# A change to a kernel

A Trainium2 kernel in Tile. Each change is traced through the code before it is run; then its result is given, and at the end why.

## The inputs

From the reference program:

~~~python
D_MODEL = 1024
BATCH = 1
SEQ = 512
DEPTH = 2
HEAD_DIM = 64
A_Q_HEADS = 8
A_KV_HEADS = 2
A_BLOCK = 128
WINDOW = 128
ROPE_THETA = 10000.0
B_HEADS = 8
GRID_W = 64
NA_MAX_KH = 8
NA_KW = 16
NA_QBLOCK_W = 16
NA_SPAN_W = 2 * NA_KW
A_Q_DIM = A_Q_HEADS * HEAD_DIM
A_KV_DIM = A_KV_HEADS * HEAD_DIM
B_DIM = B_HEADS * HEAD_DIM
ATTN_IN = A_Q_DIM + 2 * A_KV_DIM + 3 * B_DIM
ATTN_OUT = A_Q_DIM + B_DIM
SSM_D_INNER = 2 * D_MODEL
SSM_HEAD_DIM = 64
SSM_HEADS = SSM_D_INNER // SSM_HEAD_DIM
SSM_GROUPS = 8
SSM_STATE = 128
SSM_CONV = 5
SSM_CHUNK = 128
SSM_CONV_DIM = SSM_D_INNER + 2 * SSM_GROUPS * SSM_STATE
SSM_IN = SSM_D_INNER + SSM_CONV_DIM + 2 * SSM_HEADS
D_FF = 4 * D_MODEL
DN_ALPHA = (2 * DEPTH) ** 0.25
DN_BETA = (8 * DEPTH) ** -0.25
LN_EPS = 1e-5
RMS_EPS = 1e-5
NEG_INF = -1e30
N_ATTN_LAYERS = (DEPTH + 1) // 2
N_SSM_LAYERS = DEPTH // 2
kernel_name = "hybrid_window_natten_ssd_encoder"
_drawn_inputs = setup_inputs
def setup_inputs(seed: int = 0) -> dict:
    key = jax.random.key(seed)
    ks = jax.random.split(key, 20)
    f32 = jnp.float32
    nrm = lambda k, shp, sc: jax.random.normal(k, shp, f32) * sc
    dt0 = jnp.exp(jax.random.uniform(ks[9], (N_SSM_LAYERS, 2 * SSM_HEADS), f32,
                                     jnp.log(1e-3), jnp.log(1e-1)))
    return {
        "x": nrm(ks[0], (BATCH, SEQ, D_MODEL), 1.0),
        "attn_w_in": nrm(ks[1], (N_ATTN_LAYERS, D_MODEL, ATTN_IN), D_MODEL ** -0.5),
        "attn_sink": nrm(ks[2], (N_ATTN_LAYERS, A_Q_HEADS), 1.0),
        "attn_rpb": nrm(ks[3], (N_ATTN_LAYERS, B_HEADS, 2 * NA_MAX_KH - 1, 2 * NA_KW - 1), 0.1),
        "attn_w_out": nrm(ks[4], (N_ATTN_LAYERS, ATTN_OUT, D_MODEL), ATTN_OUT ** -0.5 * DN_BETA),
        "ssm_w_in": nrm(ks[5], (N_SSM_LAYERS, D_MODEL, SSM_IN), D_MODEL ** -0.5),
        "ssm_conv_w": nrm(ks[6], (N_SSM_LAYERS, SSM_CONV, SSM_CONV_DIM), SSM_CONV ** -0.5),
        "ssm_conv_b": nrm(ks[7], (N_SSM_LAYERS, SSM_CONV_DIM), 0.02),
        "ssm_dt_bias": dt0 + jnp.log(-jnp.expm1(-dt0)),
        "ssm_A_log": jnp.log(jax.random.uniform(ks[10], (N_SSM_LAYERS, 2, SSM_HEADS), f32, 1.0, 16.0)),
        "ssm_D": 1.0 + nrm(ks[11], (N_SSM_LAYERS, SSM_HEADS), 0.05),
        "ssm_norm_w": 1.0 + nrm(ks[12], (N_SSM_LAYERS, SSM_D_INNER), 0.05),
        "ssm_w_out": nrm(ks[13], (N_SSM_LAYERS, SSM_D_INNER, D_MODEL), SSM_D_INNER ** -0.5 * DN_BETA),
        "mlp_w1": nrm(ks[14], (DEPTH, D_MODEL, D_FF), D_MODEL ** -0.5),
        "mlp_w2": nrm(ks[15], (DEPTH, D_FF, D_MODEL), D_FF ** -0.5 * DN_BETA),
        "ln1_g": 1.0 + nrm(ks[16], (DEPTH, D_MODEL), 0.05),
        "ln1_b": nrm(ks[17], (DEPTH, D_MODEL), 0.02),
        "ln2_g": 1.0 + nrm(ks[18], (DEPTH, D_MODEL), 0.05),
        "ln2_b": nrm(ks[19], (DEPTH, D_MODEL), 0.02),
    }
def setup_inputs(seed=0):
    import zlib
    import numpy as np
    out = dict(_drawn_inputs(seed))
    spreads = {}
    factors = {'attn_sink': 8.0,
     'attn_rpb': 8.0,
     'ssm_conv_b': 5.224,
     'ssm_D': 6.158,
     'ssm_norm_w': 3.328}
    for name, (base, spread) in spreads.items():
        noise = np.random.default_rng([zlib.crc32(name.encode()), seed]).standard_normal(out[name].shape)
        drawn = base * np.exp(spread * noise) if base else spread * noise
        out[name] = __import__('jax').numpy.asarray(drawn.astype(out[name].dtype))
    for name, factor in factors.items():
        out[name] = (out[name] * factor).astype(out[name].dtype)
    return out
~~~

## The kernel

This version passes the check below. Parts that the changes do not touch are left out, as marked.

~~~python
from contextlib import ExitStack
import numpy as np
import concourse.bass as bass
import concourse.tile as tile
from concourse import mybir
from concourse._compat import with_exitstack
F32 = mybir.dt.float32
F32R = mybir.dt.float32r
AF = mybir.ActivationFunctionType
ALU = mybir.AluOpType
PSUM = bass.MemoryType.PSUM
DRAM = bass.MemoryType.DRAM
P = 128
T = 512
D = 1024
NT = T // P
KD = D // P
# ... lines 18 to 23 left out
G = 8
# ... lines 25 to 33 left out
class Weights:
# ... lines 35 to 42 left out
        self.at = 0
    def prepare(self, after=(), between=None):
# ... lines 45 to 52 left out
        raw = pool.tile([P, 1024], F32, name="w_raw")
# ... lines 54 to 71 left out
    def pop(self):
        return self.ready.pop(0) if self.ready else self.next()
    def next(self, after=()):
        while len(self.ready) < self.ahead + 1 and self.at < len(self.sources):
            self.prepare(after)
        return self.ready.pop(0)
# ... lines 78 to 87 left out
def tile_encoder_trunk(ctx: ExitStack, tc: tile.TileContext, a: dict, out: bass.AP, stop=None):
    nc = tc.nc
    PE, ACT, DVE, POOL = nc.tensor, nc.scalar, nc.vector, nc.gpsimd
    const = ctx.enter_context(tc.tile_pool(name="const", bufs=1))
# ... lines 92 to 105 left out
    def bc(ap, shape):
        return ap.broadcast_to(shape)
# ... lines 108 to 130 left out
    with tc.tile_pool(name="xload", bufs=KD) as xload:
# ... lines 132 to 156 left out
    ac_tok = const.tile([P, NT, 64], F32)
    wdec = const.tile([P, NT, 64], F32)
# ... lines 159 to 169 left out
        PE.matmul(ps, lhs_h, rhs_h, start=first, stop=False)
        PE.matmul(ps, lhs_h, rhs_l, start=False, stop=False)
        PE.matmul(ps, lhs_l, rhs_h, start=False, stop=last)
    def project(ps, chunk, xh, xl, cols=slice(0, T), m=P):
# ... lines 174 to 183 left out
    def run(steps):
        for _ in steps:
            pass
    def split_out(src, hi, lo):
        ACT.activation(hi, src, AF.Copy)
        return DVE.tensor_tensor(lo, src, hi.bitcast(F32), op=ALU.subtract)
    def sweep_lead(yh, yl, banks, chunks, n, first=0):
# ... lines 191 to 202 left out
    class Main:
# ... lines 204 to 222 left out
        def sweep(self, yh, yl, scale_res, finish=None, begun=None, within=None, between=None):
            n = len(yh)
            for hf in range(2):
# ... lines 226 to 236 left out
                for t in range(NT):
# ... lines 238 to 243 left out
                    for p in range(pieces):
# ... lines 245 to 255 left out
                        if scale_res:
                            self.drained = DVE.scalar_tensor_tensor(r[:, pc], r[:, pc], ALPHA, ps,
                                                     op0=ALU.mult, op1=ALU.add)
                        else:
                            DVE.tensor_tensor(r[:, pc], r[:, pc], ps, op=ALU.add)
                        if finish is not None:
                            if hf == 0 and t == 0:
                                self.stats = self.lnp.tile([P, NT, 6], F32, name="stats")
                            if hf == 0:
# ... lines 265 to 267 left out
                    if finish is not None and hf == 1:
                        DVE.tensor_copy(stats[:, 0, :], self.stats[:, t, :])
                        self.norm(t, stats)
# ... lines 271 to 273 left out
        def norm(self, t, stats):
# ... lines 275 to 278 left out
            DVE.tensor_scalar(ve, mv[:, 1:2], LN_EPS, None, op0=ALU.add)
            DVE.tensor_scalar(neg, mv[:, 0:1], -1.0, None, op0=ALU.mult)
            rstd = self.tmp.tile([P, 1], F32, name="rstd")
            POOL.tensor_tensor(rstd, ve, half, op=ALU.pow)
            halves = [slice(hf * 512, hf * 512 + 512) for hf in range(2)]
            us = [self.tmp.tile([P, 512], F32, name="ln_u") for _ in halves]
            for u, cols in zip(us, halves):
                DVE.scalar_tensor_tensor(u, self.res[t][:, cols], neg, self.g[:, cols],
                                         op0=ALU.add, op1=ALU.mult)
            for u, cols in zip(us, halves):
                self.last = DVE.scalar_tensor_tensor(self.res[t][:, cols], u, rstd, self.b[:, cols],
                                                     op0=ALU.mult, op1=ALU.add),
        def new_xT(self):
            self.xT = self.x_slots.hi(), self.x_slots.lo()
        def transpose(self, t):
            ts = slice(t * P, t * P + P)
            for kk in range(KD // 4):
                ks = slice(kk * 4, kk * 4 + 4)
                ps = self.bank("t")
                for j in range(4):
                    k = kk * 4 + j
                    PE.transpose(ps[:, j * P:j * P + P], self.res[t][:, k * P:k * P + P], ident)
                ps_v = ps.rearrange("p (j t) -> p j t", j=4)
                self.turned = split_out(ps_v, self.xT[0][:, ks, ts], self.xT[1][:, ks, ts]),
        def first_tiles(self, n, m=P, then=None):
            xh, xl = rows_of(self.xT[0]), rows_of(self.xT[1])
            chunks = [weights.next(self.last) for i in range(n)]
            banks = [mm_bank() for _ in range(n)]
            ms = m if isinstance(m, tuple) else (m,) * n
            for hf in range(2):
                for i in range(n):
                    project(banks[i], chunks[i], xh, xl, slice(hf * 256, hf * 256 + 256), ms[i])
                    if hf == 0 and i in (1, 2):
                        self.transpose(i + 1)
                    if hf == 1 and then is not None:
                        then(i, banks)
            return banks
        def mlp(self, layer, ends):
            xh, xl = rows_of(self.xT[0]), rows_of(self.xT[1])
            hh, hl = rows_of(self.h_slots.hi()), rows_of(self.h_slots.lo())
            def act(ps, i):
# ... lines 320 to 323 left out
                DVE.tensor_tensor(s, r, r, op=ALU.mult)
                DVE.tensor_tensor(hl[i], s, hh[i].bitcast(F32), op=ALU.subtract)
            for q in range(4):
                first = 0
                if q == 0:
                    first = 4
                    for i, ps in enumerate(self.first_tiles(first)):
                        act(ps, i)
                for i in range(first, 8):
                    ps = mm_bank()
                    project(ps, weights.next(), xh, xl)
# ... lines 335 to 347 left out
    def attention(stack):
        ap = stack.enter_context(tc.tile_pool(name="att", bufs=1))
        wk = stack.enter_context(tc.tile_pool(name="attw", bufs=2))
# ... lines 351 to 362 left out
        DVE.tensor_scalar(nsink, sink, -1.0, None, op0=ALU.mult)
        def rope(ps):
            sw = wk.tile([P, T], F32, name="sw", bufs=1)
            for q, s in enumerate((1, 0, 3, 2)):
                ACT.activation(sw[32 * q:32 * q + 32, :], ps[32 * s:32 * s + 32, :], AF.Copy)
            r = wk.tile([P, T], F32, name="rot", bufs=1)
            DVE.tensor_tensor(r, ps, cos, op=ALU.mult)
            POOL.tensor_tensor(sw, sw, sin, op=ALU.mult)
            DVE.tensor_tensor(r, r, sw, op=ALU.add)
            return r
        def stack_q(src):
            res = []
            for e in range(2):
                s = slice(64 * e, 64 * e + 64)
                o = slice(64 - 64 * e, 128 - 64 * e)
                st = wk.tile([P, T], F32R, name="qst", bufs=5)
                ACT.activation(st[s, :], src[s, :], AF.Copy, scale=QSCALE)
                DVE.scalar_tensor_tensor(st[o, :], src[s, :], QSCALE, st[s, :].bitcast(F32),
                                         op0=ALU.mult, op1=ALU.subtract)
                res.append(st)
# ... lines 383 to 391 left out
        def proj(ps):
            return project_steps(ps, weights.next(), xh, xl)
        vb_d = dram.tile([T, 512], F32, name="vb_d")
        banks = [mm_bank() for _ in range(NT)]
        for c in range(4):
            wh, wl = weights.next()
# ... lines 398 to 410 left out
        run(proj(ka_ps))
        ka = rope(ka_ps)
        k_a = []
        for e in range(2):
            kh = ap.tile([P, T], F32R, name=f"kah{e}")
            kl = ap.tile([P, T], F32R, name=f"kal{e}")
            k_a.append(stack_k(ka, e, kh, kl))
        va_ps = mm_bank()
        run(proj(va_ps))
        vaT = wk.tile([P, T], F32, name="sw", bufs=1)
        ACT.activation(vaT, va_ps, AF.Copy)
        va = ap.tile([P, NT, P], F32)
        def prepare_a(pair, to):
            ps = mm_bank()
            yield from proj(ps)
            to["q"] = stack_q(rope(ps))
            to["k"] = k_a[pair // 2]
        def prepare_b(pair, to):
            vj = wk.tile([P, 4, 2, P], F32, name="vj", bufs=2)
# ... lines 430 to 436 left out
            bias = []
            for e in range(2):
                raw = wk.tile([P, 8, 48], F32, name="rpb", bufs=2)
                nc.sync.dma_start(out=raw.rearrange("p r w -> p (r w)"), in_=a["rpb"][2 * pair + e])
                row = []
                for ty in range(3):
                    bt = wk.tile([P, 8, 32], F32, name=f"bias{ty}", bufs=4)
                    POOL.tensor_tensor(bt, raw[:, :, NA_OFF[ty]:NA_OFF[ty] + 32],
                                       bc(nmask[:, ty:ty + 1, :], [P, 8, 32]), op=ALU.add)
                    row.append(bt)
                bias.append(row)
            to["bias"] = bias
            kps = mm_bank()
            yield from proj(kps)
            to["k"] = []
            for e in range(2):
                kh = wk.tile([P, T], F32R, name="kh", bufs=3)
                kl = wk.tile([P, T], F32R, name="kl", bufs=3)
                to["k"].append(stack_k(kps, e, kh, kl))
            qps = mm_bank()
            yield from proj(qps)
            qb = wk.tile([P, T], F32, name="rot", bufs=1)
# ... lines 459 to 461 left out
        class UnitA:
# ... lines 463 to 466 left out
            def scores(self):
# ... lines 468 to 470 left out
                rm = wk.tile([P, 2], F32, name="rm", bufs=4)
                kh, kl = env["k"]
                self.s = []
                for e in range(2):
                    s_ps = bank("s")
                    q = env["q"][e][:, n * P:n * P + P]
                    PE.matmul(s_ps[:, :w], q, kh[:, keys], start=True, stop=False)
                    PE.matmul(s_ps[:, :w], q, kl[:, keys], start=False, stop=True)
                    s = wk.tile([P, 384], F32, name="s", bufs=6)
                    DVE.tensor_tensor_reduce(s[:, :w], s_ps[:, :w], amask[:, m0:m0 + w], 1.0, NEG,
                                             ALU.add, ALU.max, rm[:, e:e + 1])
                    self.s.append(s)
                hs = slice(2 * self.pair, 2 * self.pair + 2)
                nm = wk.tile([P, 2], F32, name="nm", bufs=4)
                DVE.scalar_tensor_tensor(nm, rm, -1.0, nsink[:, hs], op0=ALU.mult, op1=ALU.min)
                es = wk.tile([P, 2], F32, name="es", bufs=4)
                DVE.tensor_tensor(es, sink[:, hs], nm, op=ALU.add)
                den = wk.tile([P, 2], F32, name="den", bufs=4)
                for e in range(2):
                    ACT.activation(self.s[e][:, :w], self.s[e][:, :w], AF.Exp, bias=nm[:, e:e + 1],
                                   accum_out=den[:, e:e + 1])
                ACT.activation(es, es, AF.Exp)
                rc = wk.tile([P, 2], F32, name="rc", bufs=4)
                DVE.tensor_tensor(den, den, es, op=ALU.add)
                DVE.reciprocal(rc, den)
                for e in range(2):
                    POOL.tensor_tensor(self.s[e][:, :w], self.s[e][:, :w], bc(rc[:, e:e + 1], [P, w]),
                                       op=ALU.mult)
            def turn(self):
                self.pt = []
                for e in range(2):
                    t_ps = bank("t") if e == 0 or self.pair == 3 else mm_bank()
                    for i in range(len(self.blocks)):
                        PE.transpose(t_ps[:, i * P:i * P + P], self.s[e][:, i * P:i * P + P], ident)
                    pt = wk.tile([P, 512], F32, name="pt", bufs=4)
                    ACT.activation(pt[:, :self.w], t_ps[:, :self.w], AF.Copy)
                    self.pt.append(pt)
                    yield
            def values(self):
# ... lines 510 to 513 left out
                for i, b in enumerate(self.blocks):
                    for e in range(2):
                        PE.matmul(o_ps[64 * e:64 * e + 64, self.n * P:self.n * P + P], va[:, b, kv:kv + 64],
# ... lines 517 to 521 left out
        class UnitB:
            def __init__(self, pair, j, env):
                self.pair, self.j, self.env = pair, j, env
            def scores(self):
                j, env = self.j, self.env
                s_ps = bank("s")
                rm = wk.tile([P, 2], F32, name="rm", bufs=4)
                nm = wk.tile([P, 2], F32, name="nm", bufs=4)
                den = wk.tile([P, 2], F32, name="den", bufs=4)
                rc = wk.tile([P, 2], F32, name="rc", bufs=4)
                s = wk.tile([P, 512], F32, name="sb", bufs=3)
                for e in range(2):
                    es = slice(256 * e, 256 * e + 256)
                    for i, kk in enumerate(env["k"][e]):
                        PE.matmul(s_ps[:, es], env["q"][e][:, j * P:j * P + P],
                                  kk.rearrange("p (r c) -> p r c", c=64)[:, :, NA_START[j]:NA_START[j] + 32],
                                  start=(i == 0), stop=(i == 1))
                for e in range(2):
                    es = slice(256 * e, 256 * e + 256)
                    DVE.tensor_tensor_reduce(
                        s[:, es], s_ps[:, es], env["bias"][e][NA_TYPE[j]].rearrange("p r c -> p (r c)"),
                        1.0, NEG, ALU.add, ALU.max, rm[:, e:e + 1])
                DVE.tensor_scalar(nm, rm, -1.0, None, op0=ALU.mult)
                for e in range(2):
                    es = slice(256 * e, 256 * e + 256)
                    ACT.activation(s[:, es], s[:, es], AF.Exp, bias=nm[:, e:e + 1], accum_out=den[:, e:e + 1])
                DVE.reciprocal(rc, den)
                s_v = s.rearrange("p (e k) -> p e k", e=2)
                POOL.tensor_tensor(s_v, s_v, bc(rc.unsqueeze(2), [P, 2, 256]), op=ALU.mult)
                self.s = s
            def turn(self):
                t_ps = bank("t")
                for i in range(4):
                    PE.transpose(t_ps[:, i * P:i * P + P], self.s[:, i * P:i * P + P], ident)
                self.pt = wk.tile([P, 512], F32, name="pt", bufs=4)
                ACT.activation(self.pt, t_ps, AF.Copy)
                yield
                yield
            def values(self):
# ... lines 561 to 565 left out
                for kt in range(2):
                    for e in range(2):
                        PE.matmul(o_v[64 * e:64 * e + 64, :, 16 * j:16 * j + 16],
# ... lines 569 to 574 left out
        envs = [{} for _ in range(8)]
        preparations = [prepare_a(i // 2, envs[i]) if i % 2 == 0 else prepare_b(i // 2, envs[i])
                        for i in range(8)]
        yh, yl = [], []
        oh, ol = [], []
        begun = {}
        def first_sweep():
            begun["banks"] = [mm_bank() for _ in range(NT)]
            begun["gen"] = sweep_lead(yh, yl, begun["banks"], 4, 8)
            yield from begun["gen"]
        run(preparations[0])
        v_ps = bank("s")
        for c in range(NT):
            PE.transpose(v_ps[:, c * P:c * P + P], vaT[:, c * P:c * P + P], ident)
        ACT.activation(va.rearrange("p c d -> p (c d)"), v_ps, AF.Copy)
        run(preparations[1])
# ... lines 591 to 598 left out
        for i in range(len(units) + lag + 1):
            p = i // 4
            if i % 4 == 0 and p < 8:
                if p + 2 < 8:
                    if filler is not None:
                        run(filler)
                    filler = preparations[p + 2]
                elif p == 6:
                    run(filler)
                    filler = first_sweep()
            def fill(slot):
                for _ in range(int(rates[p][4 * (i % 4) + slot])):
                    next(filler, None)
            if i < len(units):
                units[i].scores()
            fill(0)
            if 0 <= i - lag < len(units):
                for slot, _ in enumerate(units[i - lag].turn()):
                    fill(1 + slot)
            else:
                fill(1)
                fill(2)
            if 0 <= i - lag - 1 < len(units):
                o_ps = units[i - lag - 1].values()
                if o_ps is not None:
                    if not yh:
                        oh, ol = rows_of(slots_b.hi()), rows_of(slots_b.lo())
                    h1, h2 = oh[len(yh)], ol[len(yh)]
                    split_out(o_ps, h1, h2)
                    yh.append(h1)
                    yl.append(h2)
            fill(3)
        run(filler)
        return yh, yl, begun["banks"]
    def flat(t):
        return t.rearrange("p c h -> p (c h)")
    def step_sizes(main, ps):
        u_h = main.tmp.tile([P, T], F32, name="relu")
        ACT.activation(u_h[:64, :], ps[:64, :], AF.Identity, bias=dtb)
        dps = main.bank("t")
        for c in range(NT):
            PE.transpose(dps[:, c * 64:c * 64 + 64], u_h[:64, c * P:c * P + P], ident[:64, :64])
        u, e, w = flat(ac_tok), flat(wdec), flat(dt_tok)
        DVE.tensor_copy(u, dps[:, :256])
        DVE.scalar_tensor_tensor(e, u, -1.0, u, op0=ALU.mult, op1=ALU.max)
        pin(ACT.activation(e, e, AF.Exp, scale=-1.0))
        DVE.tensor_scalar(w, e, 1.0, None, op0=ALU.add)
        d = main.tmp.tile([P, T], F32, name="sq")[:, :256]
        DVE.scalar_tensor_tensor(d, w, -1.0, e, op0=ALU.add, op1=ALU.subtract)
        DVE.reciprocal(e, w)
        DVE.tensor_tensor(d, d, e, op=ALU.mult)
        pin(ACT.activation(w, w, AF.Ln))
        DVE.tensor_tensor(w, w, d, op=ALU.subtract)
        DVE.scalar_tensor_tensor(w, u, 0.0, w, op0=ALU.max, op1=ALU.add)
        DVE.tensor_scalar(flat(ac_tok), w, 1.0e-37, None, op0=ALU.max)
        pin(ACT.activation(flat(ac_tok), flat(ac_tok), AF.Ln))
        DVE.tensor_tensor(wdec, dt_tok, bc(an.unsqueeze(1), [P, NT, 64]), op=ALU.mult)
    pinned = []
    def pin(ins):
        if pinned:
            in_order(ins, pinned[-1])
        pinned.append(ins)
    def ssd(stack, main, banks, finish):
        xh, xl = rows_of(main.xT[0]), rows_of(main.xT[1])
        late = stack.enter_context(tc.tile_pool(name="ssdl", bufs=2))
        wk = stack.enter_context(tc.tile_pool(name="ssdw", bufs=2))
        bank = banks_of(stack, {"y": 2, "aux": 2})
        dmask = late.tile([P, 2, P], F32, name="dmask", bufs=1)
# ... lines 667 to 675 stand in the diff
                PE.matmul(cps[0:32, cs], a_tok[:, c, 0:32], trif, start=True, stop=True)
                PE.matmul(cps[32:64, cs], a_tok[:, c, 32:64], trib, start=True, stop=True)
            acT = wk.tile([P, T], F32, name="e", bufs=6)
            acT = acT[:64, :]
            ACT.activation(acT, cps[:64, :], AF.Copy)
            nc.sync.dma_start(out=ac_d, in_=acT)
            tps = bank("aux")
            for c in range(NT):
                PE.matmul(tps[:, c * 64:c * 64 + 32], trif, a_tok[:, c, 0:32], start=True, stop=True)
                PE.matmul(tps[:, c * 64 + 32:c * 64 + 64], trib, a_tok[:, c, 32:64], start=True, stop=True)
            PE.matmul(tps[:, 256:], ones, a_tok.rearrange("p c h -> p (c h)"), start=True, stop=True)
            DVE.tensor_tensor(flat(ac_tok), flat(ac_tok), tps[:, :256], op=ALU.subtract)
            DVE.tensor_tensor(flat(wdec), flat(ac_tok), tps[:, 256:], op=ALU.add)
            tot = tps[:, 256:].rearrange("p (c d h) -> p c d h", d=2, h=32)
            for s in range(2):
                for d in range(2):
                    DVE.tensor_copy(cdec[:, s, d, :], tot[:, 2 - s if d else 1 + s, d, :])
        def dt_exps():
            wd = wdec.rearrange("p c h -> p (c h)")
            pin(ACT.activation(wd, wd, AF.Exp))
            cd = cdec.rearrange("p s d h -> p (s d h)")
            pin(ACT.activation(cd, cd, AF.Exp))
        def conv(ps, i, name, bufs):
            acc = wk.tile([P, T], F32, name=name, bufs=bufs)
            ACT.activation(acc, ps, AF.Identity, bias=cb_[:, i:i + 1], scale=cw[:, i, 2:3])
            for k, lo_o, lo_i, n in ((0, 2, 0, T - 2), (1, 1, 0, T - 1), (3, 0, 1, T - 1), (4, 0, 2, T - 2)):
                DVE.scalar_tensor_tensor(acc[:, lo_o:lo_o + n], ps[:, lo_i:lo_i + n], cw[:, i, k:k + 1],
                                         acc[:, lo_o:lo_o + n], op0=ALU.mult, op1=ALU.add)
            return acc
# ... lines 705 to 712 stand in the diff
            tiles[key] = conv(ps, i, name, bufs)
        def spare():
            def pairs(name, bufs, n):
                return [wk.tile([P, T], F32R, name=name, bufs=bufs) for _ in range(n)]
            yield pairs("bt", 2, 1) + pairs("ct", 2, 1)
            yield pairs("xs", 4, 2)
            for _ in range(2):
                t = wk.tile([P, 2, T], F32R, name="r", bufs=2)
                yield t[:, 0, :], t[:, 1, :]
            for _ in range(1):
                t = wk.tile([P, 2, T], F32R, name="tb", bufs=2)
                yield t[:, 0, :], t[:, 1, :]
# ... lines 725 to 732 stand in the diff
                zs = [banks[3]] if g == 0 else []
                for j in range(len(zs), 2):
# ... lines 735 to 793 stand in the diff
                PE.transpose(ps[:, c * P:c * P + P], src[:, c * P:c * P + P], ident)
            t = wk.tile([P, NT, P], F32, name=name, bufs=1)
            if dve:
                DVE.tensor_copy(t.rearrange("p c f -> p (c f)"), ps)
            else:
                ACT.activation(t.rearrange("p c f -> p (c f)"), ps, AF.Copy)
            return t
        def scaled(g, ys):
            qs = []
            for j in range(2):
                q = late.tile([P, T], F32, name=f"q{j}", bufs=1)
                ACT.activation(q, ys[j], AF.Square)
                qs.append(q)
            DVE.tensor_tensor(qs[0], qs[0], qs[1], op=ALU.add)
            yield
            sps = bank("aux")
            if g + 1 < G:
                for c in range(NT):
                    PE.matmul(sps[32 * c:32 * c + 32, :P], ones[:, :32], qs[0][:, c * P:c * P + P],
                              start=True, stop=True)
                sums = late.tile([P, T], F32, name="q1", bufs=1)[:, :P]
                ACT.activation(sums, sps[:, :P], AF.Copy)
                yield
                sps = bank("aux")
                PE.transpose(sps[:, :P], sums, ident)
                sums = sps[:, :P].rearrange("p (c r) -> p c r", c=NT)[:, :, 0]
            else:
                for c in range(NT):
                    PE.matmul(sps[:, c:c + 1], qs[0][:, c * P:c * P + P], ones[:, 0:1], start=True, stop=True)
                sums = sps[:, :NT]
            rstd = late.tile([P, NT], F32, name="rstd", bufs=2)
            DVE.tensor_scalar(rstd, sums, 1.0 / 256.0, RMS_EPS, op0=ALU.mult, op1=ALU.add)
            POOL.tensor_tensor(rstd, rstd, bc(half, [P, NT]), op=ALU.pow)
            row = late.tile([P, T], F32, name="q1", bufs=1)
            yield
            if g + 1 < G:
                tps = bank("aux")
                PE.transpose(tps[:NT, :P], rstd, ident)
                rt = late.tile([P, T], F32, name="q0", bufs=1)[:NT, :P]
# ... lines 833 to 838 stand in the diff
                row = bank("y")
                for c in range(NT):
                    PE.matmul(row[:, c * P:c * P + P], wide[:, c, :], ident, start=True, stop=True)
            for j, y in enumerate(ys):
                DVE.scalar_tensor_tensor(y, y, nw[:, 2 * g + j:2 * g + j + 1], row, op0=ALU.mult, op1=ALU.mult)
# ... lines 844 to 877 stand in the diff
                    c = i + 1 - d
                    s = c - 1 if d == 0 else 2 - c
# ... lines 880 to 902 stand in the diff
                PE.matmul(cps[:, cs], bt[:, cs], ct[:, cs], start=True, stop=True)
            cb = late.tile([P, NT, P], F32, name="cb", bufs=1)
# ... lines 905 to 937 stand in the diff
                for d in range(2):
                    c = s if d == 0 else 3 - s
                    for j in range(2):
                        PE.matmul(ps[:, d * 256 + j * P:d * 256 + j * P + P], b_tok[:, c, :],
                                  xw[j, d][:, c - d, :, :].rearrange("p h e -> p (h e)"),
                                  start=True, stop=True)
                pv = late.tile([P, 2, 4, 64], F32, name=f"pv{s}", bufs=1)
                pf = pv.rearrange("p d h e -> p (d h e)")
                if s == 0:
                    ACT.activation(pf, ps, AF.Copy)
                else:
                    POOL.tensor_tensor(pv, prev[-1],
                                       bc(cdec[:, s - 1, :, 4 * g:4 * g + 4].unsqueeze(3), [P, 2, 4, 64]),
# ... lines 951 to 987 stand in the diff
        return out[t * P:(t + 1) * P, :]
    def store_halves(main, t):
        for hf in range(2):
            cols = slice(hf * 512, hf * 512 + 512)
            nc.sync.dma_start(out=out_rows(t)[:, cols], in_=main.res[t][:, cols])
    def body():
        with ExitStack() as st:
            yh, yl, begun = attention(st)
        x2_d = dram.tile([T, D], F32, name="x2_d")
        with ExitStack() as st:
            main = Main(st, 0, a["x"], slots_a, slots_b)
            main.more_weights(4, 68)
            main.load_ln(0)
            if stop == "attn":
                main.sweep(yh, yl, True, lambda t: nc.sync.dma_start(out=out_rows(t), in_=main.res[t]), begun)
                main.fewer_weights()
                return
            main.sweep(yh, yl, True, begun=begun, **main.overlapped())
            if stop == "mlp0":
                main.mlp(0, {"finish": lambda t: nc.sync.dma_start(out=out_rows(t), in_=main.res[t])})
                main.fewer_weights()
                return
            main.mlp(0, main.overlapped(
                lambda t: nc.sync.dma_start(out=x2_d[t * P:(t + 1) * P, :], in_=main.res[t])))
            banks = main.first_tiles(4, (64, P, P, P),
                                     lambda i, ps: step_sizes(main, ps[0]) if i == 1 else None)
            main.fewer_weights()
        yh, yl = [], []
        begun = []
        def split_y(y, pool_hi, pool_lo):
            split_out(y, pool_hi, pool_lo)
            yh.append(pool_hi)
            yl.append(pool_lo)
# ... lines 1021 to 1035 stand in the diff
            main.load_ln(2)
            main.more_weights(1, 9)
            yp = tc.tile_pool(name="yh", bufs=1)
            ypool = yp.__enter__()
            hs = rows_of(ypool.tile([P, KD, T], F32R, name="y_hi"))
            ls = rows_of(ypool.tile([P, KD, T], F32R, name="y_lo"))
            def split_again():
                yh[:] = yh[1:9] + hs
                yl[:] = yl[1:9] + ls
                for i, k in enumerate(SO_ORDER[8:]):
                    in_order(split_out(ys[k], hs[i], ls[i]), main.drained)
            if stop == "ssm":
                main.sweep(yh, yl, True, lambda t: nc.sync.dma_start(out=out_rows(t), in_=main.res[t]), begun)
                yp.__exit__(None, None, None)
                main.fewer_weights()
                return
            main.sweep(yh, yl, True, begun=begun, between=split_again, **main.overlapped())
# ... lines 1053 to 1057 left out
    with tc.manual_schedule(engines={mybir.EngineType.PE}):
# ... lines 1059 to 1067 left out
def _constants():
# ... lines 1069 to 1080 left out
    for j in (0, 1, 3):
# ... lines 1082 to 1084 left out
        nm.append(np.where((kc >= cs) & (kc < cs + 16), 0.0, NEG))
# ... lines 1086 to 1091 left out
def _layout(v):
# ... lines 1093 to 1106 left out
    wz, wx, wb, wc = (ws[:, i:i + n].reshape(D, G, n // G).transpose(1, 0, 2)
                      for i, n in ((0, 2048), (2048, 2048), (4096, 1024), (5120, 1024)))
    cols = [wb[0], wc[0], wz[0], wx[0], wb[1], wc[1], wx[1]]
    for g in range(1, G - 1):
        cols += [wb[g + 1], wc[g + 1], wz[g], wx[g + 1]]
    cols += [wz[G - 1]]
    o["w_ssm"] = _f1(np.concatenate(cols, 1))
    wo = v["ssm_w_out"][0].reshape(16, P, D)
    o["w_so"] = np.concatenate([_f2(w.reshape(2 * D, D))[8 * h:8 * h + 8] for h, w in enumerate((wo, wo[list(SO_ORDER)]))])
# ... lines 1116 to 1151 left out
~~~

## The check

Each version is built for the chip and then run in the instruction-level simulator with its race detector on. The run must end, and the outputs must be finite and agree with the reference within bounds. A version can fail by a data race, a semaphore race, a deadlock, NaN or inf, wrong values, a read of memory that it has not written, or a refusal by the build. The simulator fills memory that was never written with NaN and refuses most reads of bytes that still belong to an earlier tile. Tile gives a tile its slot at its first write; tiles of one tag take their slots in the order in which the code first writes them, while other ready work may be reordered; a deadlock over slots is found when the kernel is built. The race detector takes semaphore waits and drains, with what follows from them, as order. Queue order serves between TensorE's matmuls and transposes, except in the row-tile case below; on another engine it does not order a compute instruction's write after an earlier compute instruction's read, whatever the distance. It also counts as data races, when nothing orders them, two engines on one PSUM bank and 32-partition quadrant, reads included; two matmuls from different row tiles of one tiling mode into one bank and quadrant; and two Pool instructions in which different Q7 cores both read or both write the same 16 partitions, the cores being counted from each operand's start partition. A wait on an engine's compute instruction covers its earlier compute instructions. Most reads of SBUF or PSUM bytes last written under another tensor's name are refused, padding included.

## Change 1, to the kernel above

~~~diff
--- before.py
+++ after.py
@@ -667,9 +667,8 @@
         nc.sync.dma_start(out=dmask, in_=a["c_dmask"].rearrange("p (d l) -> p d l", d=2))
         ac_d = dram.tile([64, T], F32, name="ac_d")
         rs_d = dram.tile([G, T], F32, name="rs_d")
-        def dt_sums(fill):
+        def dt_sums():
             a_tok = wdec
-            fill(12)
             cps = bank("aux")
             for c in range(NT):
                 cs = slice(c * P, c * P + P)
@@ -705,8 +704,22 @@
         full = [P, NT, P]
         y_tiles = []
         tiles = {}
-        def silu(ap):
-            pin(ACT.activation(ap, ap, AF.Silu))
+        at = [0]
+        tasks = []
+        def due():
+            while tasks and tasks[0][0] <= at[0]:
+                tasks.pop(0)[2]()
+        def later(step, fn):
+            tasks.append((step, len(tasks) and max(t[1] for t in tasks) + 1, fn))
+            tasks.sort(key=lambda t: t[:2])
+        def fill_to(n):
+            while at[0] < n:
+                due()
+                next(steps, None)
+                at[0] += 1
+            due()
+        def silu(key):
+            pin(ACT.activation(tiles[key], tiles[key], AF.Silu))
         def convolved(i, name, bufs, key):
             ps = mm_bank()
             yield from project_steps(ps, weights.next(), xh, xl)
@@ -725,8 +738,13 @@
             yield pairs("e", 6, 2)
             yield pairs("z", 2, 2)
             yield [late.tile([P, T], F32R, name="m", bufs=3) for _ in range(2)]
+        def gate(g, j, ps):
+            z = wk.tile([P, T], F32, name="z", bufs=2)
+            pin(ACT.activation(z, ps, AF.Silu))
+            tiles["z", g, j] = z
         def stream():
             for g in range(G):
+                base = 16 + 48 * g
                 if 0 < g < G - 1:
                     yield from convolved(16 + g + 1, "bt", 2, ("b", g + 1))
                     yield from convolved(24 + g + 1, "ct", 2, ("c", g + 1))
@@ -735,59 +753,60 @@
                     zs.append(mm_bank())
                     yield from project_steps(zs[j], weights.next(), xh, xl)
                 for j in range(2):
-                    z = wk.tile([P, T], F32, name="z", bufs=2)
-                    pin(ACT.activation(z, zs[j], AF.Silu))
-                    tiles["z", g, j] = z
+                    later(base + (0 if g == 0 else 33 if g < G - 1 else 2 + 6 * j), lambda g=g, j=j, ps=zs[j]: gate(g, j, ps))
                 if g == 0:
                     for j in range(2):
                         yield from convolved(j, "xs", 4, ("x", 0, j))
-                        silu(tiles["x", 0, j])
+                        later(at[0] + 6, lambda j=j: silu(("x", 0, j)))
                     yield from convolved(17, "bt", 2, ("b", 1))
                     yield from convolved(25, "ct", 2, ("c", 1))
                 if g + 1 < G:
-                    silu(tiles["b", g + 1])
-                    silu(tiles["c", g + 1])
+                    for n in "bc":
+                        later(base + (41 if g == 0 else 34), lambda n=n, g=g: silu((n, g + 1)))
                     for j in range(2):
                         yield from convolved(2 * (g + 1) + j, "xs", 4, ("x", g + 1, j))
-                        silu(tiles["x", g + 1, j])
+                        later(base + (38, 46)[j], lambda j=j, g=g: silu(("x", g + 1, j)))
             yield from finish(y_tiles, spare())
-        def decay_inner(g, hs):
-            es = []
-            for h in hs:
-                hf = 4 * g + h
-                r = wk.tile([P, 2, T], F32, name="r", bufs=2)
+        es = {}
+        rs = {}
+        def decay_inner(g, h, load, mask, exp, total):
+            hf = 4 * g + h
+            v = {}
+            def loads():
+                v["r"] = wk.tile([P, 2, T], F32, name="r", bufs=2)
                 for d in range(2):
-                    nc.sync.dma_start(out=r[:, d, :],
+                    nc.sync.dma_start(out=v["r"][:, d, :],
                                       in_=ac_d[32 * d + hf:32 * d + hf + 1, :].partition_broadcast(P))
-                e = wk.tile([P, NT, P], F32, name="e", bufs=6)
-                x = wk.tile([P, 2, NT, P], F32, name="tb", bufs=2)
-                POOL.tensor_tensor(x, r.rearrange("p d (c l) -> p d c l", c=NT),
+            def masks():
+                v["x"] = wk.tile([P, 2, NT, P], F32, name="tb", bufs=2)
+                POOL.tensor_tensor(v["x"], v["r"].rearrange("p d (c l) -> p d c l", c=NT),
                                    bc(dmask.unsqueeze(2), [P, 2, NT, P]), op=ALU.add)
-                def exps(x=x, e=e, hf=hf):
-                    for d in range(2):
-                        for c in range(NT):
-                            pin(ACT.activation(x[:, d, c, :], x[:, d, c, :], AF.Exp,
-                                               bias=ac_tok[:, c, 32 * d + hf:32 * d + hf + 1]))
-                    POOL.tensor_tensor(e, x[:, 0], x[:, 1], op=ALU.add)
-                if g > 0:
-                    exps()
-                else:
-                    first_exps.append(exps)
-                es.append(e)
-            return es
-        def decay_rows(g):
-            rs = []
-            for j in range(2):
-                r2 = late.tile([P, 2, 384], F32, name="r2", bufs=3)
+            def exps(d, c):
+                pin(ACT.activation(v["x"][:, d, c, :], v["x"][:, d, c, :], AF.Exp,
+                                   bias=ac_tok[:, c, 32 * d + hf:32 * d + hf + 1]))
+            def sums():
+                es[g, h] = wk.tile([P, NT, P], F32, name="e", bufs=6)
+                POOL.tensor_tensor(es[g, h], v["x"][:, 0], v["x"][:, 1], op=ALU.add)
+            later(load, loads)
+            later(mask, masks)
+            for i in range(8):
+                later(exp + i // 2, lambda i=i: exps(i // NT, i % NT))
+            later(total, sums)
+        def decay_rows(g, j, load, exp):
+            r2 = []
+            def loads():
+                r2.append(late.tile([P, 2, 384], F32, name="r2", bufs=3))
                 for d in range(2):
                     for q in range(2):
                         row = 32 * d + 4 * g + 2 * j + q
                         c0 = P - P * d
-                        nc.sync.dma_start(out=r2[64 * q:64 * q + 64, d, :],
+                        nc.sync.dma_start(out=r2[0][64 * q:64 * q + 64, d, :],
                                           in_=ac_d[row:row + 1, c0:c0 + 384].partition_broadcast(64))
-                pin(ACT.activation(r2, r2, AF.Exp))
-                rs.append(r2)
-            return rs
+            def exps():
+                pin(ACT.activation(r2[0], r2[0], AF.Exp))
+                rs[g, j] = r2[0]
+            later(load, loads)
+            later(exp, exps)
         def to_tok(src, name, dve=False):
             ps = bank("aux")
             for c in range(NT):
@@ -833,6 +852,7 @@
                 ACT.activation(rt, tps[:NT, :P], AF.Copy)
                 nc.sync.dma_start(out=rs_d[g].rearrange("(c l) -> c l", c=NT), in_=rt)
                 nc.sync.dma_start(out=row, in_=rs_d[g:g + 1, :].partition_broadcast(P))
+                yield
             else:
                 wide = late.tile([P, NT, P], F32, name="q0", bufs=1)
                 ACT.activation(wide, bc(rstd.unsqueeze(2), full), AF.Copy)
@@ -844,34 +864,53 @@
             y_tiles.extend(ys)
         y_big = slots_b.hi(F32), slots_b.lo(F32)
         steps = stream()
-        first_exps = []
-        at = [0]
-        def fill(n):
-            for _ in range(n):
-                next(steps, None)
-            at[0] += n
-        def fill_to(n):
-            fill(max(0, n - at[0]))
         for i, (col, name) in enumerate(((16, "bt"), (24, "ct"))):
             tiles[name[0], 0] = conv(banks[1 + i], col, name, 2)
-        dt_sums(fill)
         for name in "bc":
-            silu(tiles[name, 0])
-        es = decay_inner(0, range(2))
+            later(3, lambda name=name: silu((name, 0)))
+        fill_to(12)
+        dt_sums()
+        later(30, dt_exps)
+        for g in range(G):
+            o = 16 + 48 * g
+            if g == 0:
+                for h, at_steps in enumerate(((14, 20, 31, 36), (15, 23, 35, 40), (25, 37, 40, 45), (26, 41, 45, 50))):
+                    decay_inner(0, h, *at_steps)
+                decay_rows(0, 0, 30, 47)
+                decay_rows(0, 1, 31, 48)
+                decay_inner(1, 0, 38, 46, 50, 56)
+                decay_inner(1, 1, 42, 51, 64, 69)
+                decay_rows(1, 0, 55, 69)
+                decay_rows(1, 1, 60, 69)
+                continue
+            if g > 1:
+                decay_rows(g, 1, o - 6, o + (20 if g == G - 1 else 1))
+            n = 4 if g in (1, G - 1) else 0
+            for h in range(2):
+                p = o + 5 * h + n
+                decay_inner(g, 2 + h, o - 7 + 4 * h, p, p + 6, p + 11)
+                if g + 1 < G:
+                    decay_inner(g + 1, h, p + 7, p + 12, p + 17, p + 22)
+            if g + 1 < G:
+                decay_rows(g + 1, 0, o + 20, o + 31)
         ys = None
         for g in range(G):
-            times = iter(tuple(352 + n for n in (1, 4, 6, 7, 9, 14, 16, 20, 25, 28, 32, 32, 33, 41)) if g == G - 1 else
-                         (9, 21, 25, 37, 44, 50, 52, 54, 58, 58, 60, 62, 62, 64) if g == 0 else
-                         [16 + 48 * g + n for n in (0, 0, 4, 6, 12, 22, 23, 27, 33, 34, 38, 41, 42, 46)])
+            o = 16 + 48 * g
+            times = iter([o + n for n in (
+                (0, 5, 8, 16, 28, 29, 30, 32, 35, 36, 39, 41, 42, 44, 46, 48) if g == 0 else
+                (0, 0, 3, 5, 12, 16, 18, 19, 22, 27, 30, 31, 35, 39, 40, 45))])
             def wait():
                 fill_to(next(times))
-            def inner(j):
-                ms = []
-                for h in (2 * j, 2 * j + 1):
-                    m = late.tile([P, NT, P], F32, name="m", bufs=3)
-                    DVE.tensor_tensor(m, cb, es[h], op=ALU.mult)
-                    ms.append(m)
-                return ms
+            def inner(h):
+                m = late.tile([P, NT, P], F32, name="m", bufs=3)
+                DVE.tensor_tensor(m, cb, es.pop((g, h)), op=ALU.mult)
+                ms.append(m)
+            def weighted(j, d):
+                t = late.tile([P, 3, 2, 64], F32, name=f"xw{j}{d}", bufs=1)
+                hd = 32 * d + 4 * g + 2 * j
+                DVE.tensor_tensor(t, x_tok[j][:, d:d + 3, :].rearrange("p c (h e) -> p c h e", h=2),
+                                  bc(wdec[:, d:d + 3, hd:hd + 2].unsqueeze(3), [P, 3, 2, 64]), op=ALU.mult)
+                xw[j, d] = t
             def from_states(j, d):
                 ops_ = bank("y")
                 for i in range(3):
@@ -880,23 +919,30 @@
                     PE.matmul(ops_[:, i * P:i * P + P],
                               prev[s][:, d, 2 * j:2 * j + 2, :].rearrange("p h e -> p (h e)"),
                               ct[:, c * P:c * P + P], start=True, stop=True)
-                DVE.tensor_tensor(rs[j][:, d, :], ops_[:, :384], rs[j][:, d, :], op=ALU.mult)
+                r = rs[g, j]
+                DVE.tensor_tensor(r[:, d, :], ops_[:, :384], r[:, d, :], op=ALU.mult)
             def within(j):
                 yps = bank("y")
                 for c in range(NT):
                     cs = slice(c * P, c * P + P)
                     for e in range(2):
                         PE.matmul(yps[64 * e:64 * e + 64, cs], x_tok[j][:, c, 64 * e:64 * e + 64],
-                                  ms[j][e][:, c, :], start=True, stop=True)
+                                  ms[2 * j + e][:, c, :], start=True, stop=True)
                 y = y_big[g // 4][:, 2 * (g % 4) + j, :]
                 DVE.scalar_tensor_tensor(y, xs[j], dsk[:, 2 * g + j:2 * g + j + 1], yps,
                                          op0=ALU.mult, op1=ALU.add)
-                POOL.tensor_tensor(y[:, P:], y[:, P:], rs[j][:, 0, :], op=ALU.add)
-                POOL.tensor_tensor(y[:, :384], y[:, :384], rs[j][:, 1, :], op=ALU.add)
+                r = rs.pop((g, j))
+                POOL.tensor_tensor(y[:, P:], y[:, P:], r[:, 0, :], op=ALU.add)
+                POOL.tensor_tensor(y[:, :384], y[:, :384], r[:, 1, :], op=ALU.add)
+                def gated(g=g):
+                    DVE.tensor_tensor(y, y, tiles.pop(("z", g, j)), op=ALU.mult)
+                later(at[0] + 5, gated)
                 return y
+            if g > 0:
+                norm = scaled(g - 1, ys)
+                later(o + 7, lambda norm=norm: next(norm))
             wait()
             bt, ct = tiles.pop(("b", g)), tiles.pop(("c", g))
-            xs = []
             cps = bank("aux")
             for c in range(NT):
                 cs = slice(c * P, c * P + P)
@@ -905,33 +951,21 @@
             DVE.tensor_copy(cb, cps.rearrange("p (c l) -> p c l", c=NT))
             wait()
             b_tok = to_tok(bt, "btok", dve=True)
-            if g == 0:
-                fill_to(25)
-                dt_exps()
-                es += decay_inner(0, range(2, 4))
-                for exps in first_exps:
-                    exps()
-                rs = decay_rows(0)
-            ms = [inner(0)]
+            xs = []
             x_tok = []
             xw = {}
+            ms = []
             for j in range(2):
                 wait()
                 xs.append(tiles.pop(("x", g, j)))
                 x_tok.append(to_tok(xs[j], f"xtok{j}"))
                 for d in range(2):
-                    t = late.tile([P, 3, 2, 64], F32, name=f"xw{j}{d}", bufs=1)
-                    hd = 32 * d + 4 * g + 2 * j
-                    DVE.tensor_tensor(t, x_tok[j][:, d:d + 3, :].rearrange("p c (h e) -> p c h e", h=2),
-                                      bc(wdec[:, d:d + 3, hd:hd + 2].unsqueeze(3), [P, 3, 2, 64]), op=ALU.mult)
-                    xw[j, d] = t
+                    later(max(at[0] + 1, 31), lambda j=j, d=d: weighted(j, d))
+            for _ in range(2):
+                wait()
+                if g > 0:
+                    next(norm)
             prev = []
-            wait()
-            if g > 0:
-                norm = scaled(g - 1, ys)
-                next(norm)
-                next(norm)
-                es += decay_inner(g, range(2, 4))
             for s in range(3):
                 wait()
                 ps = bank("aux")
@@ -951,37 +985,33 @@
                                        op=ALU.mult)
                     DVE.tensor_tensor(pf, pf, ps, op=ALU.add)
                 prev.append(pv)
-            if g + 1 < G:
-                next_es = decay_inner(g + 1, range(2))
+            for h in range(3):
+                later(at[0] + 1 + h, lambda h=h: inner(h))
+            wait()
+            if g > 0:
+                next(norm)
+                later(at[0] + 10, lambda norm=norm: run(norm))
             wait()
             from_states(0, 0)
             wait()
             from_states(0, 1)
-            if g > 0:
-                next(norm)
-            ms.append(inner(1))
             wait()
             ys = [within(0)]
-            if g + 1 < G:
-                next_rs = decay_rows(g + 1)
+            later(at[0] + 1, lambda: inner(3))
             wait()
-            if g > 0:
-                run(norm)
             from_states(1, 0)
             wait()
             from_states(1, 1)
             wait()
             ys.append(within(1))
-            for j in range(2):
-                DVE.tensor_tensor(ys[j], ys[j], tiles.pop(("z", g, j)), op=ALU.mult)
-            if g + 1 < G:
-                es, rs = next_es, next_rs
         norm = scaled(G - 1, ys)
+        fill_to(at[0] + 7)
         next(norm)
-        fill(12)
+        fill_to(at[0] + 6)
         next(norm)
-        fill(4)
+        fill_to(at[0] + 5)
         run(norm)
+        fill_to(at[0] + 80)
         run(steps)
         return y_tiles
     def out_rows(t):
@@ -1021,15 +1051,15 @@
         def first_sweep(y_tiles, spare):
             hs, ls = rows_of(slots_a.hi()), rows_of(slots_a.lo())
             split_y(y_tiles[0], *next(spare))
-            for i in range(8):
-                split_y(y_tiles[1 + i], hs[i], ls[i])
             begun.extend([mm_bank() for _ in range(NT)])
             for n, _ in enumerate(sweep_lead(yh, yl, begun, 8, 16)):
-                if n >= 12 and n % 4 == 0 and len(yh) < min(16, len(y_tiles)):
-                    split_y(y_tiles[len(yh)], *next(spare))
+                if n % 3 == 0 and len(yh) < min(16, len(y_tiles)):
+                    i = len(yh)
+                    split_y(y_tiles[i], *((hs[i - 1], ls[i - 1]) if i < 9 else next(spare)))
                 yield
         with ExitStack() as st:
-            with tc.manual_schedule(engines={mybir.EngineType.PE, mybir.EngineType.Activation, mybir.EngineType.DVE}):
+            E = mybir.EngineType
+            with tc.manual_schedule(engines={E.PE, E.Activation, E.DVE, E.Pool}):
                 ys = ssd(st, main, banks, first_sweep)
         with ExitStack() as st:
             main = Main(st, 1, x2_d, slots_b, slots_a)
~~~

### Trace

1. The hunks, in order.
   - `dt_sums` loses its `fill(12)`.
   - `silu` takes a key, and `later`, `due` and `fill_to` form a task queue.
   - `gate` writes tag "z" from an mm bank.
   - `stream` defers gates and silus.
   - `decay_inner` splits into load ("r", 2), mask ("tb", 2), exps and sum ("e", 6). `decay_rows` splits into load and exp ("r2", 3).
   - `scaled` gains a `yield`.
   - The driver has new times, and `inner` ("m", 3) and `weighted` ("xw") become tasks. The z multiply becomes `gated`.
   - `first_sweep` splits at `n % 3 == 0`.
   - Pool joins the manual schedule.

2. Do the times match the calls to `wait()`? Per g: cps 1, b_tok 1, x 2, the extra loop 2, states 3, norm 1, and then six for `from_states` and `within`. That is 16, and both tuples hold 16. For g>0 they give scores at o, x at o+3 and o+5, states at o+18, 19, 22, `within(0)` at o+35 and `within(1)` at o+45.

3. Stream position. The body of `project_steps` is left out. Forty-eight steps for six projections fit eight yields each. For g=0, z1 takes 0-8, x 8-24, b/c 24-40 and next x 40-56. Middle g: b ends at o, c at o+8, z0/z1 at o+16/o+24, x at o+32/o+40. For g=7, z runs from 344 to 360.

4. Is every silu issued before its pop?
   - x(0,0) is registered at 16, due 22, popped at 24. x(0,1) is due 30, popped at 32.
   - b/c(1) are due 57, popped at 64. x(1,0) is due 54, popped at 67. x(1,1) is due 62, popped at 69.
   - Middle g: b/c at o+34 against o+48, and x at o+38/o+46 against o+51/o+53.
   
   No `tiles[key]` lookup misses.

5. mm banks. `first_tiles` holds four, which suggests a ring of four (definition left out). banks[3] is reused by b1 from 24, after its gate at 16. For middle g, z0's bank goes to the next b (at g=6, to z0 of g=7) from o+40, after the gate at o+33. At g=7 the gates are registered in the call that also enters `first_sweep`. Its first matmul can precede them, but banks[0] there takes x(7,0)'s old slot. `due()` runs both gates before the next step, ahead of the banks that z held. No wait cycle forms.

6. "z" has two slots. z(1) is written at 97, after `gated` at 63 and 69. Middle writes at o+33 follow the last read at o+2. z(7) is written near 360, after reads at 344 and 354.

7. "r" and "tb", each two slots.
   - g=0/1 loads are 14, 15, 25, 26, 38, 42, against masks 20, 23, 37, 41. Each load follows the mask that frees its slot.
   - Masks are 20, 23, 37, 41, 46, 51, against totals 36, 40, 45, 50. Mask 37 follows 36, 41 follows 40, 46 follows 45, 51 follows 50.
   - g=1, n=4: masks 68, 73, 80, 85 need totals 56, 69, 79, 84.
   - Middle: masks o, o+5, o+12, o+17, with totals o+11, o+16 freeing the last two. Loads o+7 and o+12 follow masks o and o+5.
   - g=7: masks o+4 and o+9 have no later competitor.

   These one-step margins are exact, but still lie in code order.

8. "e", six slots: acT, then (0,0) at 36, 40, 45, 50, (1,0) at 56, (1,1) at 69 in acT's slot, (1,2) at 79 over (0,0), read at 52. (1,3) at 84 follows 53, (2,0) at 90 follows 54, (2,1) at 95 follows 59. (2,2) at 123 follows (1,0)'s read at 87. Each sum exists before `es.pop`: g=7's last is o+20, popped at o+36.

9. "m", three slots: the fourth product at `within(0)`+1 reuses one read in `within(0)`. Does the late lambda see another group's `ms`? `inner(3)` runs at o+36, before `within(1)` at o+45, so the names are still this group's. `weighted` runs at 31/33 for g=0, after `dt_exps` at 30, and at o+4/o+6 later, before states at o+18.

10. "r2", three slots: loads 30, 31, 55, 60. The fourth needs `within(0)` at 58, which precedes it. (2,0) at 84 follows 64, (2,1) at 106 follows 99, (3,0) at 132 follows 109. Exps at 47/48 precede `from_states` at 55, and (7,1)'s at o+20 precedes o+39.

11. Norm generator. `gated` for j=1 falls at the next o+2 (for g=0, at 69), and `scaled` starts at o+7. Further advances are o+12, o+16, o+27 and `run` at o+37. The added yield leaves the DVE read of `row` to the last. q1 passes from square to sums to row after each predecessor's reader, and the next group writes q1 at o+55. For G-1, `gated` at 402 precedes the start at 404. The last-group branch needs two advances and a `run`, as written.

12. Spare slots for the sweep. Eight pairs are needed, for i=0 and 9..15, and eight are yielded. At 360 bt/ct take b(6) and c(6), already read. xs at n=24 takes x(6) slots. r, tb and e come after the decay work. z waits past 402, m past `within(1)`. `hs`/`ls` are first written after the last projection read the x slots. Split order is still 0..15.

13. Could the sweep outrun the splits? The last norm ends at step 415, n=54, so i=14 is split at n=57 and i=15 at n=60. If `sweep_lead` used one y per four steps without stalling, y 14 would be wanted at n=56. Its body (191-202) is left out, so whether it stalls for `yh` is not printed. No fault is established by the printed lines.

14. Pool in manual order. Masks, sums, state products, y additions and `pow` now issue in code order. Each operand was produced earlier in that order and each slot counted there was freed earlier (steps 7-11), so the fixed queues likely close no cycle. All these Pool operands are in SBUF from partition 0, so no PSUM operand and no shifted core ranges appear. The Trainium skill's GPSIMD page says consecutive Pool instructions do not synchronize cores. Here lanes stay on their own partitions and Tile adds waits for the overlaps in `y`.

15. Arithmetic is unchanged: every product, exp and sum survives. The z multiply still follows both Pool adds and precedes the square. The riskiest new accesses are the tb mask writes one step after their sum, closed by `later(total, sums)` ordered below the next mask. What remains is the hidden pacing of `sweep_lead`. The forecast is a pass.

Verdict before the run: it passes the check (chance of passing: 71 in 100).

### Result

The version passed the check. It also gave the right result on a Trainium2 chip.

## Why change 1 passed

A near version deadlocked:

~~~text
DeadlockException: Deadlock detected!
Tile r_5723 (needed by I-5724, InstDMACopy from kernel.py::778) is waiting for a slot of tag 'r' (without tag= or offset=, a tile's tag is its name) of pool 'ssdw' (bufs=2); all of that tag's slots are held by r_5620, r_5646.
Tile tb_5644 (needed by I-5645, InstTensorTensor from kernel.py::782) is waiting for a slot of tag 'tb' (without tag= or offset=, a tile's tag is its name) of pool 'ssdw' (bufs=2); all of that tag's slots are held by tb_5570, tb_5618.
[cut]
~~~

From that version to this one (the hunks that bear on the fault; 2 others are left out):

~~~diff
--- before.py
+++ after.py
@@ -875,19 +875,23 @@
             o = 16 + 48 * g
             if g == 0:
-                for h in range(4):
-                    decay_inner(0, h, 15 + 5 * h, 20 + 5 * h, 31 + 4 * h, 36 + 4 * h)
+                for h, at_steps in enumerate(((14, 20, 31, 36), (15, 23, 35, 40), (25, 37, 40, 45), (26, 41, 45, 50))):
+                    decay_inner(0, h, *at_steps)
                 decay_rows(0, 0, 30, 47)
                 decay_rows(0, 1, 31, 48)
-                decay_inner(1, 0, 37, 42, 49, 55)
-                decay_inner(1, 1, 41, 46, 64, 69)
-            else:
-                n = 4 if g == 1 else 0
-                decay_rows(g, 1, o - 6, o + 1 + n)
-                for h in range(2):
-                    decay_inner(g, 2 + h, o - 7 + 4 * h, o + 5 * h + n, o + 6 + 5 * h + n, o + 11 + 5 * h + n)
-                    if g + 1 < G:
-                        decay_inner(g + 1, h, o + 7 + 5 * h + n, o + 12 + 5 * h + n, o + 17 + 5 * h + n, o + 22 + 5 * h + n)
-            if g + 1 < G and g > 0 or g == 0:
-                decay_rows(g + 1, 0, o + 20, o + 31) if g > 0 else decay_rows(1, 0, 55, 69)
+                decay_inner(1, 0, 38, 46, 50, 56)
+                decay_inner(1, 1, 42, 51, 64, 69)
+                decay_rows(1, 0, 55, 69)
+                decay_rows(1, 1, 60, 69)
+                continue
+            if g > 1:
+                decay_rows(g, 1, o - 6, o + (20 if g == G - 1 else 1))
+            n = 4 if g in (1, G - 1) else 0
+            for h in range(2):
+                p = o + 5 * h + n
+                decay_inner(g, 2 + h, o - 7 + 4 * h, p, p + 6, p + 11)
+                if g + 1 < G:
+                    decay_inner(g + 1, h, p + 7, p + 12, p + 17, p + 22)
+            if g + 1 < G:
+                decay_rows(g + 1, 0, o + 20, o + 31)
         ys = None
         for g in range(G):
~~~

The easiest place to break was tag `tb`, `bufs=2`. In `decay_inner` the mask makes the tile's first write on Pool, and `sums`, its last reader, is also on Pool. With `E.Pool` in `manual_schedule`, Pool issues in code order, so a third mask issued before the first total waits on an instruction behind itself.

The near version used `20 + 5 * h` for masks and `36 + 4 * h` for totals. Its masks fall at 20, 25, 30 and 35, and its first total at 36. The third mask, at 30, finds both slots held. The message says this: `tb_5644`, needed by an `InstTensorTensor`, waits on `tb_5570` and `tb_5618`. These are likely heads 2, 0 and 1 of group 0. `r_5723`, likely the load of (1, 0) at 37, then waits on `r_5620` and `r_5646`, likely the loads of heads 2 and 3, whose masks never run.

The passing tuples put masks at 20, 23, 37, 41, then 46 and 51, with totals at 36, 40, 45 and 50. From the third on, each mask follows the total that frees its slot. The loads at 25, 26, 38 and 42 follow masks 20, 23, 37 and 41. The rule comes from the code and the message.

The trace in hindsight. Step 7 decided it. It counted both slots of `r` and `tb` against loads, masks and totals, and found the one-step margins that the near version lacked for the third to sixth masks; from mask 68 on, each mask of the near version too followed the total that frees its slot. Step 14 tied this to the Pool order.

One false phrase stands in step 7: g=7's masks "have no later competitor". `spare()` writes one more `tb` tile, at n=33 near step 393. It is harmless, since the last total is at 352 + 20 = 372, and step 12 covers it.

Steps 3 and 5 guessed the eight yields per projection and the ring of four banks. Step 12 takes the x slots to be `slots_a` from lines left out. Step 13 left the pacing of `sweep_lead` open. The pass settles that these built and ran correctly here; it does not print their bodies.

To carry over. When an engine is added to a manual schedule and its work is retimed, list for each tag the first write of tile n + bufs against the last reader of tile n in code order. A write that comes earlier on the same in-order engine deadlocks at build if no other slot of that tag can come free before it.
